# A change to a kernel

A Trainium2 kernel in Tile. Each change is traced through the code before it is run; then its result is given, and at the end why.

## The inputs

From the reference program:

~~~python
D_MODEL = 1024
BATCH = 1
SEQ = 256
DEPTH = 2
N_BRANCH = 4
MIX_W = D_MODEL // N_BRANCH
HEAD_DIM = 64
CONV_A_K = 31
NA_HEADS = MIX_W // HEAD_DIM
NA_ROWS = 8
NA_COLS = 16
GRID_W = 64
DIL_HEADS = MIX_W // HEAD_DIM
DIL_PAIRS = ((128, 1), (512, 4), (2048, 16))
SWA_Q_HEADS = MIX_W // HEAD_DIM
SWA_KV_HEADS = SWA_Q_HEADS // 2
SWA_WINDOW = 128
Q_BLOCK = 128
ROPE_THETA = 500000.0
ROPE_DIMS = HEAD_DIM // 4
D_FF = 2816
FFN_CONV_K = 3
EPS = 1e-6
NEG_INF = -1e30
IN_SIZES = (
    N_BRANCH * D_MODEL,
    2 * MIX_W,
    3 * NA_HEADS * HEAD_DIM,
    3 * DIL_HEADS * HEAD_DIM,
    SWA_Q_HEADS * HEAD_DIM,
    2 * SWA_KV_HEADS * HEAD_DIM,
)
N_IN = sum(IN_SIZES)
IN_SPLITS = [int(s) for s in np.cumsum(IN_SIZES)[:-1]]
CTX_LEN = 256
N_MOD = 9
D_MIX = 1024
F_GROUPS = 4
F_GROUP_DIM = 64
F_W = F_GROUPS * F_GROUP_DIM
CONV_HEADS = 4
CONV_HEAD_DIM = 64
CONV_W = CONV_HEADS * CONV_HEAD_DIM
CONV_K = 3
MLA_HEADS = 8
QK_NOPE = 64
QK_ROPE = 32
V_DIM = 64
OFF_F = 0
def setup_inputs(seed=0):
    out = dict(first_inputs(seed))
    for name, value in second_inputs(seed + 1).items():
        if name != "x":
            out[name + "_2"] = value
    return out
def setup_inputs(seed=0):
    import zlib
    import numpy as np
    out = dict(_drawn_inputs(seed))
    spreads = {}
    factors = {'g_mix': 3.826,
     'gate_b': 8.0,
     'a_conv_b': 5.487,
     'a_ln_g': 4.441,
     'a_ln_b': 8.0,
     'na_qn': 8.0,
     'na_kn': 8.0,
     'na_rpb': 3.624,
     'dil_qn': 8.0,
     'dil_kn': 8.0,
     'swa_qn': 8.0,
     'swa_kn': 8.0,
     'swa_sink': 8.0,
     'g_ffn': 2.687,
     'ffn_conv_b': 5.36,
     'ctx_2': 5.291,
     'ffn1_norm_2': 8.0,
     'mix_norm_2': 7.998,
     'q_norm_2': 64.0,
     'w_uq_2': 2.941,
     'kv_norm_2': 64.0,
     'ffn2_norm_2': 64.0,
     'final_norm_2': 8.162}
    for name, (base, spread) in spreads.items():
        noise = np.random.default_rng([zlib.crc32(name.encode()), seed]).standard_normal(out[name].shape)
        drawn = base * np.exp(spread * noise) if base else spread * noise
        out[name] = __import__('jax').numpy.asarray(drawn.astype(out[name].dtype))
    for name, factor in factors.items():
        out[name] = (out[name] * factor).astype(out[name].dtype)
    return out
~~~

## The kernel

This version passes the check below. Parts that the changes do not touch are left out, as marked.

~~~python
import math
from contextlib import ExitStack
import numpy as np
import concourse.bass as bass
import concourse.tile as tile
from concourse import mybir
from concourse.masks import make_identity
F32 = mybir.dt.float32
F32R = mybir.dt.float32r
BF16 = mybir.dt.bfloat16
AF = mybir.ActivationFunctionType
ALU = mybir.AluOpType
AX = mybir.AxisListType
P = 128
D = 1024
KD = 8
T = 256
DFF = 2816
KF = DFF // P
HF = KF // 2
LAYERS = 2
NU = 2
CHUNKS = ((0, 8), (8, 15), (15, 22))
EPS = 1e-6
NEG = -1e30
ATT_SCALE = 96.0 ** -0.5
_C1 = {}
_C2 = {}
def _columns(table, widths):
    o = 0
    for name, n in widths:
        table[name] = (o, n)
        o += n
    return o
# ... lines 35 to 37 left out
NF = 176
# ... lines 39 to 41 left out
def _cols(v):
    return v.reshape(-1, P).T
def _wtiles(w, cols):
    k, n = w.shape
    return w.reshape(k // P, P, n // cols, cols).transpose(2, 1, 0, 3)
def _qk_gain(g, rope):
    a = np.array(g, np.float32)
    if rope:
        a[:16] = 1.0
    return np.concatenate([a, a])
# ... lines 52 to 67 left out
    def ups(wu):
        pairs = wu.reshape(LAYERS, D, 2, KF, P).transpose(0, 1, 3, 2, 4).reshape(LAYERS, D, 2 * DFF)
        return np.stack([_wtiles(pairs[l], P) for l in range(LAYERS)])
    def downs(wd):
        return wd.reshape(LAYERS, 2, HF, P, KD, P).transpose(0, 1, 4, 3, 2, 5)
    o["w1u"] = ups(f["w_up"])
    o["w1d"] = downs(f["w_down"])
    def downs2(wd):
        return wd.reshape(LAYERS, KF, P, KD, P).transpose(0, 3, 2, 1, 4)
# ... lines 77 to 97 left out
    def put(t, table, name, l, v):
        s, n = table[name]
        t[l, :, s:s + n] = v
# ... lines 101 to 170 left out
class Net:
    def __init__(self, tc, ctx, aps, out):
        self.tc, self.nc, self.ctx, self.a, self.out = tc, tc.nc, ctx, aps, out
        pool = lambda name, bufs=1, **kw: ctx.enter_context(tc.tile_pool(name=name, bufs=bufs, **kw))
        self.const = pool("const")
        self.big = pool("big")
        self.psum = pool("psum", 8, space=bass.MemoryType.PSUM)
        self.mods = []
        self.hold = -1
        self.p_second = None
        self.nid = 0
        self.phase = ""
        self.gt = {}
    def nm(self, s):
        self.nid += 1
        return f"{self.phase}{s}{self.nid}"
    def t(self, tag, shape, bufs, dt=F32, pool=None):
        return (pool or self.big).tile(shape, dt, tag=tag, bufs=bufs, name=self.nm(tag))
    def ps(self, tag="ps", bufs=4):
        return self.psum.tile([P, 512], F32, tag=tag, bufs=bufs, name=self.nm(tag))
    def psc(self):
        return self.ps("sc", 2)
    def ptp(self):
        return self.ps("tp", 2)
    def f1(self):
        return self.t("f1", [P, 256], 4)
    def nq(self):
        return self.t("nq", [P, 256], 2)
    def f2(self):
        if self.p_second:
            return self.t("f2", [P, 512], 3, pool=self.p_second)
        return self.t("f2", [P, 512], 4, pool=self.p_first)
    def r4(self, *shape, more=False):
        if more:
            x = self.t("r4b", [P, 1028], 8, F32R, pool=self.p_second)
        else:
            x = self.t("r4", [P, 1028], 15, F32R)
        n = 1
        for v in shape:
            n *= v
        x = x[:, :n]
        if shape:
            names = "abcd"[:len(shape)]
            x = x.rearrange(f"p ({' '.join(names)}) -> p {' '.join(names)}",
                            **{n: s for n, s in zip(names[1:], shape[1:])})
        return x
    def raw(self, src):
        a, b = src.shape[1:]
        x = self.t("raw", [P, 1024], 4)[:, :a * b].rearrange("p (a b) -> p a b", a=a)
        self.nc.sync.dma_start(x, src)
        return x
    def weights(self, src, raw=None):
        a, b = src.shape[1:]
        x = self.raw(src) if raw is None else raw
        hi = self.t("whi", [P, 1024], 4, F32R)[:, :a * b].rearrange("p (a b) -> p a b", a=a)
        lo = self.t("wlo", [P, 1024], 4, F32R)[:, :a * b].rearrange("p (a b) -> p a b", a=a)
        if self.hold == 0:
            with self.tc.issue_after(self.root[0].ins), self.tc.issue_after(self.root[1].ins):
                self.split = self.parts(hi, lo, x)[1]
        else:
            self.split = self.parts(hi, lo, x)[1]
        self.hold -= 1
        return hi, lo
    def weights_half(self, src):
        x = self.raw(src)
        w = self.t("wm", [P, D], 2, F32R).rearrange("p (h a b) -> p h a b", h=2, a=4)
        self.parts(w[:, 0], w[:, 1], x)
        return w[:, 0], w[:, 1]
    def parts(self, hi, lo, src):
        act = self.nc.scalar.copy(hi, src)
        return act, self.nc.vector.tensor_tensor(lo, src, hi, ALU.subtract)
    def mm3(self, ps, L, R, st, sp, skip=False):
        mm = self.nc.tensor.matmul
        mm(ps, L[0], R[0], start=st, stop=False, skip_group_check=skip)
        mm(ps, L[0], R[1], start=False, stop=False, skip_group_check=skip)
        mm(ps, L[1], R[0], start=False, stop=sp, skip_group_check=skip)
# ... lines 247 to 259 left out
    def norm_fin(self, st, w=256, f=1.0):
        nc = self.nc
        ps = self.ptp()[:, :w]
        nc.tensor.matmul(ps, self.ones, st["S"], start=True, stop=False)
        nc.tensor.matmul(ps, self.ones, st["q"], start=False, stop=True)
        return self.rsqrt(ps, w, f)
    def rsqrt(self, ps, w, f=1.0):
# ... lines 267 to 279 left out
    def setup(self):
        nc, c = self.nc, self.const
        self.ident = c.tile([P, P], F32, name="ident")
        make_identity(nc, self.ident)
        self.ones = c.tile([P, P], F32, name="ones")
        nc.vector.memset(self.ones, 1.0 / D)
        self.eps_sq = c.tile([P, 1], F32, name="eps_sq")
        nc.vector.memset(self.eps_sq, 1.0 / EPS ** 2)
        self.eps = c.tile([P, 1], F32, name="eps")
        nc.scalar.activation(self.eps, self.eps_sq, AF.Abs_reciprocal_sqrt)
        self.xs = c.tile([P, KD, T], F32, name="xs")
        gx = c.tile([P, 32], F32, name="gx")
# ... lines 292 to 322 left out
        self.M = [[[c.tile([P, 24], F32, name=f"M{l}{s}{i}") for i in range(3)] for s in range(2)] for l in range(LAYERS)]
        self.A, self.B, self.G = {}, {}, {}
    def setup_later(self):
# ... lines 326 to 329 left out
        self.pf = c.tile([P, LAYERS, NF], F32, name="pf")
        nc.sync.dma_start(self.pf, p1[:, :, 0:NF])
        self.p2 = c.tile([P, LAYERS, N2], F32, name="p2")
        nc.sync.dma_start(self.p2, self.a["p2"].rearrange("l p n -> p l n"))
        self.cond = c.tile([P, 2, D], F32, name="cond")
# ... lines 335 to 352 left out
    def ctx_root(self):
        st = {}
        for i in range(2):
            x = self.raw(self.a["cT"][:, 4 * i:4 * i + 4, :])
            for j in range(4):
                self.norm_add(st, 4 * i + j, KD, x[:, j, :])
        self.Rc = self.t("Rc", [P, T], 1, pool=self.const)
        self.nc.vector.tensor_copy(self.Rc, self.norm_fin(st))
    def warm(self, after):
        x = self.t("warm", [P, 1], 2, pool=self.const)
        with self.tc.issue_after(after.ins):
            self.nc.scalar.activation(x, self.eps_sq, AF.Abs_reciprocal_sqrt)
        self.eps = x
    def c1(self, l, name, i, n=1):
        o = _C1[name][0] + i
        return self.pf[:, l, o:o + n] if o < NF else self.p1[:, l, o - NF:o - NF + n]
    def c2(self, l, name, i, n=1):
        o, _ = _C2[name]
        return self.p2[:, l, o + i:o + i + n]
    def queue_mods(self):
        for l in range(LAYERS):
            for step in range(3):
                for j in range(24):
                    for s in range(1 if l == 1 and 24 * step + j >= 40 else 2):
                        self.mods.append((l, step, j, s))
    def mod_step(self, n, upto=(LAYERS,)):
        nc = self.nc
        with self.tc.issue_after(self.split.ins):
            while n and self.mods and self.mods[0] < upto:
                n -= 1
                l, step, j, s = self.mods.pop(0)
                if s == 0:
                    self.wm = self.t("wm", [P, D], 2)
                    nc.sync.dma_start(self.wm, self.a["wm"][l, 24 * step + j])
                junk = self.t("junk", [P, D], 1, BF16)
                nc.vector.scalar_tensor_tensor(junk, self.wm, 1.0, self.cond[:, s, :], ALU.mult, ALU.mult,
                                               accum_out=self.M[l][s][step][:, j:j + 1])
    def mod_in(self, l, step):
# ... lines 391 to 393 left out
        for s in range(2):
# ... lines 395 to 397 left out
            M = self.M[l][s][step]
            nc.vector.tensor_tensor(self.BB[:, :, s], M[:, 0:8], self.c2(l, "b_mod", 24 * step, 8), ALU.add)
            A = self.t("MA", [P, 8], 4, pool=self.p_second)
# ... lines 401 to 403 left out
    def mod_out(self, l, step):
        nc = self.nc
        self.mod_step(999, (l, step, 24))
        for s in range(2):
            if s == 1 and l == 1 and step >= 1:
                continue
            G = self.t("MG", [P, 8], 4, pool=self.p_second)
            nc.vector.tensor_tensor(G, self.M[l][s][step][:, 16:24], self.c2(l, "b_mod", 24 * step + 16, 8), ALU.add)
            if step != 1:
                nc.vector.tensor_scalar(G, G, 0.5, None, ALU.mult)
            self.G[s] = G
    def mod_gate(self, l, step, d):
        self.mod_step(999, (l, step, 17 + d))
        if d == 0:
            for s in range(2):
                self.G[s] = self.t("MG", [P, 8], 4, pool=self.p_second)
        for s in range(2):
            self.nc.vector.tensor_scalar(self.G[s][:, d:d + 1], self.M[l][s][step][:, 16 + d:17 + d],
                                         self.c2(l, "b_mod", 24 * step + 16 + d), 0.5, ALU.add, ALU.mult)
    def h1(self, gain, R):
        nc = self.nc
        for k in range(KD):
            if k % 2 == 0:
                pair = self.r4(2, 2, T)
            f = self.f1()
            nc.vector.scalar_tensor_tensor(f, self.xs[:, k, :], gain[:, k:k + 1], R, ALU.mult, ALU.mult)
            self.parts(pair[:, k % 2, 0, :], pair[:, k % 2, 1, :], f)
            yield pair[:, k % 2, 0, :], pair[:, k % 2, 1, :]
    def add_x(self, st, d, ps, f=1.0):
        last = self.nc.vector.scalar_tensor_tensor(self.xs[:, d, :], ps, f, self.xs[:, d, :], ALU.mult, ALU.add)
        self.norm_add(st, d, KD, self.xs[:, d, :])
        if self.gain is not None:
            self.gained(d)
        return last
    def gained(self, d):
        if d == 0:
            self.pre = []
        if d % 2 == 0:
            self.pair = self.r4(2, 2, T)
        hi, lo = self.pair[:, d % 2, 0, :], self.pair[:, d % 2, 1, :]
        g = self.gain[:, d:d + 1]
        self.nc.scalar.activation(hi, self.xs[:, d, :], AF.Copy, scale=g)
        self.nc.vector.scalar_tensor_tensor(lo, self.xs[:, d, :], g, hi, ALU.mult, ALU.subtract)
        self.pre.append((hi, lo))
    def mix1(self, l, R):
        nc, a = self.nc, self.a
        big = self.p_first
# ... lines 451 to 454 left out
        def rope_tables():
            if l == 0:
                self.rope1 = self.t("rope1", [P, 2, 2, 16], 1, pool=big)
                nc.sync.dma_start(self.rope1, a["rope1"])
            g16 = self.f2()[:, :448].rearrange("p (a b c) -> p a b c", a=2, b=14)
            nc.sync.dma_start(g16, a["g16"][l])
            for tt in range(2):
                for cs in range(2):
                    nc.vector.tensor_tensor(rt[:, tt, cs], g16[:, cs],
                                            self.rope1[:, tt, cs, :].unsqueeze(1).to_broadcast([P, 14, 16]), ALU.mult)
        self.phase = "qkv"
        QK = [[self.t("gt", [P, 4 * T], 4, pool=big)[:, :n].rearrange("p (a b) -> p a b", b=64) for n in (1024, 384)]
              for _ in range(2)]
        V = [self.t("V1", [P, 640], 2, pool=big) for _ in range(2)]
# ... lines 469 to 493 left out
        def to_heads(i):
            self.phase = "tr"
            ps = self.ptp()[:, :T]
            for tt in range(2):
                x = QK[tt][i // 8][:, 2 * (i % 8):2 * (i % 8) + 2, :].rearrange("p a b -> p (a b)")
                nc.tensor.transpose(ps[:, tt * P:tt * P + P], x, self.ident)
            g = self.c1(l, "qkg", i)
            hi, lo = pairs[i // 2][:, i % 2, 0, :], pairs[i // 2][:, i % 2, 1, :]
            nc.scalar.activation(hi, ps, AF.Copy, scale=g)
            nc.vector.scalar_tensor_tensor(lo, ps, g, hi, ALU.mult, ALU.subtract)
            qkT[i] = (hi, lo)
# ... lines 505 to 507 left out
        for c in range(4):
# ... lines 509 to 513 left out
            for q in range(4):
                W = first[q] if q < len(first) else self.weights(a["w1q"][l, c, q])
# ... lines 516 to 555 left out
        Y = {}
# ... lines 557 to 567 left out
        def work(k):
            if 0 <= k < len(heads):
                next(heads[k])
        def more(n):
            for _ in range(n):
                if fill:
                    fill.pop(0)()
                if conv:
                    with self.tc.issue_after(self.split.ins):
                        next(conv, None)
        for slot in range(len(heads) + 2):
# ... lines 579 to 594 left out
        for _ in conv:
# ... lines 596 to 614 left out
    def load_next(self):
        self.first = [self.weights(x) for x in self.next]
    def norm_end(self, st, cols=False):
        self.hold = 0
        R = self.norm_fin(st)
        if cols:
            root = self.root
            self.cols = self.token_root(st)
            self.root = root
        return R
    def token_root(self, st):
        nc = self.nc
        ps = self.ptp()[:, :2]
        for tt in range(2):
            c = slice(tt * P, tt * P + P)
            nc.tensor.matmul(ps[:, tt:tt + 1], st["S"][:, c], self.ones[:, 0:1], start=True, stop=False)
            nc.tensor.matmul(ps[:, tt:tt + 1], st["q"][:, c], self.ones[:, 0:1], start=False, stop=True)
        return self.rsqrt(ps, 2)
    def times(self, src, h, n=T, bank=None):
        W = src if isinstance(src, tuple) else self.weights(src)
        ps = (bank or self.ps)()[:, :n]
        for k in range(KD):
            self.mm3(ps, (W[0][:, k, :], W[1][:, k, :]), h[k], k == 0, k == KD - 1)
        return ps
# ... lines 639 to 655 left out
    def conv(self, l, us, Y):
# ... lines 657 to 671 left out
        ps = self.ptp()[:, :T]
        nc.tensor.matmul(ps, self.ones, y[0], start=True, stop=False)
        nc.tensor.matmul(ps, self.ones, y[1], start=False, stop=True)
# ... lines 675 to 682 left out
        ps = self.ptp()[:, :T]
        nc.tensor.matmul(ps, self.ones, sq[0], start=True, stop=False)
        nc.tensor.matmul(ps, self.ones, sq[1], start=False, stop=True)
        yield
        self.phase = "co"
        R = self.rsqrt(ps, T, 4.0)
# ... lines 689 to 704 left out
    def heads1(self):
        yt = self.r4(2, 2, T)
        return [(yt[:, j, 0, :], yt[:, j, 1, :]) for j in range(2)], yt
    def attend1(self, l, kind, p, qkT, V, yt):
        nc = self.nc
        big = self.p_first
# ... lines 711 to 752 left out
        PT = self.t("r4", [P, 1028], 15)[:, :1024].rearrange("p (a b c) -> p a b c", a=2, b=2)
# ... lines 754 to 764 left out
        py = self.ptp()[:, :T]
# ... lines 766 to 773 left out
    def values(self, py, V, PT):
        n = len(V)
        for kt in range(n):
            for e in range(2):
                d = slice(64 * e, 64 * e + 64)
                self.nc.tensor.matmul(py[d, :], V[kt][:, d], PT[e][kt], start=kt == 0, stop=kt == n - 1)
    def gates(self, l, n, h):
        nc = self.nc
        def unit(d):
            self.phase = f"g{n}"
            if d % 4 == 0:
                self.gt[n, d // 4] = self.t("gt", [P, 4 * T], 4, pool=self.p_first).rearrange("p (a b) -> p a b", a=4)
            ps = self.times(self.a["w1g"][l, 8 * n + d], h)
            nc.scalar.activation(self.gt[n, d // 4][:, d % 4, :], ps, AF.Tanh, scale=0.5,
                                 bias=self.g["hb", l][:, 8 * n + d:8 * n + d + 1])
        return [lambda d=d: unit(d) for d in range(KD)]
    def branch(self, l, n, Y, mixed):
        nc = self.nc
        W = {}
        def unit(c, j):
# ... lines 794 to 805 left out
            else:
                tmp = self.f2().rearrange("p (a b) -> p a b", a=2)
                nc.vector.scalar_tensor_tensor(tmp, gt, 1.0, ps, ALU.add, ALU.mult)
                nc.vector.tensor_tensor(m, m, tmp, ALU.add)
        return [lambda c=c, j=j: unit(c, j) for c in range(2) for j in range(2)]
    def ffn1(self, l, R):
        nc, a = self.nc, self.a
# ... lines 813 to 816 left out
        W = self.weights(a["w1u"][l, 2])
# ... lines 818 to 820 left out
        for j in range(KF):
            if j % 2 == 0:
                pair = self.r4(2, 2, T)
            us = []
            for i in range(2):
                if j:
                    ps = self.times(W if 2 * j + i == 2 else a["w1u"][l, 2 * j + i], h)
                else:
                    ps = self.f1()
                    nc.vector.tensor_tensor(ps, first[i], R, ALU.mult)
                if l == 1 and j % 3 == 2 and i == 0:
                    self.mod_step(1, (0, 0, 16))
                c = KF * i + j
                u = self.f1()
                nc.scalar.activation(u, ps, AF.Identity, bias=self.c1(l, "fb", c), scale=self.c1(l, "fw", 44 + c))
                nc.vector.scalar_tensor_tensor(u[:, 1:T], ps[:, 0:T - 1], self.c1(l, "fw", c), u[:, 1:T],
                                               ALU.mult, ALU.add)
                nc.vector.scalar_tensor_tensor(u[:, 0:T - 1], ps[:, 1:T], self.c1(l, "fw", 88 + c), u[:, 0:T - 1],
                                               ALU.mult, ALU.add)
                us.append(u)
            s = self.f1()
            act = nc.scalar.activation(s, us[0], AF.Silu)
            if l == 0 and j == 8:
                with self.tc.issue_after(act.ins):
                    nc.scalar.activation(self.cond, self.cond, AF.Silu)
            nc.vector.tensor_tensor(s, s, us[1], ALU.mult)
            self.parts(pair[:, j % 2, 0, :], pair[:, j % 2, 1, :], s)
            g.append((pair[:, j % 2, 0, :], pair[:, j % 2, 1, :]))
        st = {}
        self.phase = "dn"
        for d in range(KD):
            if l == 1 and d == 5:
                self.mod_in(0, 0)
                for k in range(5):
                    self.ahead(0, k, 0)
            ps = self.ps()[:, :T]
            for half in range(2):
                for k0, k1 in ((0, 6), (6, 11)):
                    W = self.weights(a["w1d"][l, half, d, :, k0:k1, :])
                    if k0 == 0 and (l == 0 or d < 4):
                        self.mod_step(1, (0, 0, 16))
                    if l == 1 and d in (5, 6):
                        k = 4 * (d - 5) + 2 * half + (k0 > 0)
                        with self.tc.issue_after(self.split.ins):
                            self.ahead(1, k, 0)
                    for k in range(k0, k1):
                        kk = half * HF + k
                        self.mm3(ps, (W[0][:, k - k0, :], W[1][:, k - k0, :]), g[kk], kk == 0, kk == KF - 1)
            if d == KD - 1:
                self.load_next()
            self.add_x(st, d, ps)
            if l == 1 and d >= 5:
                self.ahead(0, d, 0)
            if d == 5:
                self.warm(st["sq"])
        return self.norm_end(st, l == 0)
    def h2(self, s, R, x, k):
        nc = self.nc
        X = (self.xs, self.cs)[s]
        c = slice(s * T, s * T + T)
        f = self.f1()
        nc.vector.scalar_tensor_tensor(f, X[:, k, :], self.A[s][:, k:k + 1], R, ALU.mult, ALU.mult)
        b = self.B[s][:, k:k + 1]
        nc.scalar.activation(x[:, 0, c], f, AF.Identity, bias=b)
        nc.vector.scalar_tensor_tensor(x[:, 1, c], f, b, x[:, 0, c], ALU.add, ALU.subtract)
    def streams(self, Rs, ss, xs, third):
        for s in ss:
            for k in range(KD):
                if k == 5 and s == 0:
                    W = self.weights(third)
                self.h2(s, Rs[s], xs[k], k)
        return W
    def ahead(self, s, d, n4):
        nc = self.nc
        if d == 0 and s == 0:
            self.pre2 = {}
        if d not in self.pre2:
            x = self.r4(1028, more=d >= n4)
            self.pre2[d] = [[x[:, o:o + n] for o in (b, b + n)] for b, n in ((0, T + 2), (516, T))]
        if s == 0:
            b = [y[:, T:T + 2] for y in self.pre2[d][0]]
            self.parts(b[0], b[1], self.BB[:, d, :])
        x = [y[:, 0:T] for y in self.pre2[d][s]]
        X = (self.xs, self.cs)[s][:, d, :]
        a = self.A[s][:, d:d + 1]
        nc.scalar.activation(x[0], X, AF.Copy, scale=a)
        nc.vector.scalar_tensor_tensor(x[1], X, a, x[0], ALU.mult, ALU.subtract)
    def firsts(self, ns, more=()):
        Ws = self.first + list(more)
        pairs = []
        for j in range(len(Ws) // 2):
            pss = [self.psc() if j % 2 else self.ps() for _ in range(2)]
            pc = self.ps() if ns == 2 else None
            pss = [x[:, 0:T + 2] for x in pss] + [pc[:, i * T:i * T + T] for i in range(2) if ns == 2]
            pairs.append(pss)
            W = [w if isinstance(w, tuple) else None for w in Ws[2 * j:2 * j + 2]]
            for s, i in [(s, i) for s in range(ns) for i in range(2)] if j == 0 else [(s, i) for i in range(2) for s in range(ns)]:
                if W[i] is None:
                    W[i] = self.weights(Ws[2 * j + i])
                for k in range(KD):
                    self.mm3(pss[2 * s + i], (W[i][0][:, k, :], W[i][1][:, k, :]), self.pre2[k][s], k == 0, k == KD - 1)
        return pairs
    def rooted(self, outs, pss, Rs):
        nc = self.nc
        b = self.t("bs", [P, 4], 2, pool=self.p_second)
        for i in range(2):
            nc.vector.tensor_copy(b[:, 2 * i:2 * i + 2], pss[i][:, T:T + 2])
        for s, R in enumerate(Rs):
            for i in range(2):
                nc.vector.tensor_tensor(outs[i][:, s * T:s * T + T], pss[2 * s + i][:, 0:T], R, ALU.mult)
        return b
    def first_two(self, h):
        W = self.first
        pss = [self.ps()[:, :T] for _ in W]
        for k in range(KD):
            for w, ps in zip(W, pss):
                self.mm3(ps, (w[0][:, k, :], w[1][:, k, :]), h[k], k == 0, k == KD - 1)
        return pss
    def gated_add(self, s, d, ps):
        X = (self.xs, self.cs)[s]
        return self.nc.vector.scalar_tensor_tensor(X[:, d, :], ps, self.G[s][:, d:d + 1], X[:, d, :],
                                                   ALU.mult, ALU.add)
    def sums(self, Rs, more):
        nc = self.nc
        X = (self.xs, self.cs)
        self.B7 = {n: [] for n in ("x1", "x2", "c2", "t1", "t2", "t3", "t4")}
        tiles = (self.r4(1024, more=m) for m in more)
        def h(out, s, k):
            nc.vector.scalar_tensor_tensor(out, X[s][:, k, :], self.A[s][:, k:k + 1], Rs[s], ALU.mult, ALU.mult)
            nc.scalar.activation(out, out, AF.Identity, bias=self.B[s][:, k:k + 1])
        def two(f, a, b):
            x = next(tiles).rearrange("p (a b) -> p a b", a=2)
            self.parts(x[:, 0], x[:, 1], f)
            self.B7[a].append((x[:, 0, :T], x[:, 1, :T]))
            self.B7[b].append((x[:, 0, T:], x[:, 1, T:]))
        for k in range(4):
            c1, t3 = self.f1(), self.f1()
            f, f1 = self.f2(), self.f2()
            h(c1, 1, k)
            h(f[:, T:], 1, k + 4)
            nc.vector.tensor_tensor(t3, f[:, T:], c1, ALU.subtract)
            h(f1[:, :T], 0, k)
            nc.vector.tensor_tensor(f1[:, T:], f1[:, :T], c1, ALU.subtract)
            two(f1, "x1", "t1")
            nc.vector.scalar_tensor_tensor(f[:, :T], f1[:, T:], -1.0, f[:, T:], ALU.mult, ALU.subtract)
            two(f, "t2", "c2")
            f1 = self.f2()
            h(f1[:, :T], 0, k + 4)
            nc.vector.scalar_tensor_tensor(f1[:, T:], f[:, :T], -1.0, f1[:, :T], ALU.mult, ALU.subtract)
            two(f1, "x2", "t4")
            if k % 2 == 0:
                y = next(tiles).rearrange("p (a b) -> p a b", a=4)
            o = 2 * (k % 2)
            self.parts(y[:, o], y[:, o + 1], t3)
            self.B7["t3"].append((y[:, o], y[:, o + 1]))
    def seven(self, gate, up):
        nc = self.nc
        r1, r2 = self.raw(gate), self.raw(up)
        h = slice(0, 4), slice(4, 8)
        s = self.t("es", [P, 1024], 2, pool=self.p_second).rearrange("p (a b) -> p a b", a=8)
        W = {}
        def split(x, a, b=None):
            n = x.shape[1]
            hi, lo = [self.t(t, [P, 1024], 4, F32R)[:, :n * P].rearrange("p (a b) -> p a b", a=n)
                      for t in ("whi", "wlo")]
            self.split = self.parts(hi, lo, x)[1]
            W[a] = hi[:, h[0]], lo[:, h[0]]
            if b:
                W[b] = hi[:, h[1]], lo[:, h[1]]
        add = lambda o, a, b: nc.vector.tensor_tensor(o, a, b, ALU.add)
        split(r1, "11", "12")
        nc.sync.dma_start(s[:, h[1]], up[:, h[0]])
        nc.gpsimd.dma_start(s[:, h[1]], up[:, h[1]], accum_op=ALU.add)
        nc.gpsimd.dma_start(r2[:, h[0]], gate[:, h[0]], accum_op=ALU.add)
        add(s[:, h[0]], s[:, h[1]], r1[:, h[0]])
        split(s, "s2", "s1")
        split(r2, "s3", "22")
        add(r1[:, h[1]], s[:, h[0]], r1[:, h[1]])
        split(r1[:, h[1]], "s4")
        return W
    def product(self, ps, W, B, st, sp):
        for k in range(4):
            self.mm3(ps, (W[0][:, k, :], W[1][:, k, :]), self.B7[B][k], st and k == 0, sp and k == 3, True)
    def begin(self, gate, up):
        nc = self.nc
        u = {"W": self.seven(gate, up)}
        W = u["W"]
        u["r1"] = r1 = self.ps()[:, :T]
        self.product(r1, W["11"], "x1", True, False)
        m1 = self.f1()
        nc.scalar.copy(m1, r1)
        r2 = self.ps()[:, :T]
        self.product(r2, W["12"], "x2", True, True)
        u["y"] = self.f2()
        nc.vector.tensor_tensor(u["y"][:, :T], m1, r2, ALU.add)
        nc.scalar.activation(u["y"][:, :T], u["y"][:, :T], AF.Silu)
        return u
    def middle(self, u, between):
        nc = self.nc
        W, r1 = u["W"], u["r1"]
        self.product(r1, W["s2"], "t2", False, False)
        u["u2"] = self.f1()
        nc.scalar.copy(u["u2"], r1)
        between()
        u["r3"] = r3 = self.psc()[:, :T]
        self.product(r3, W["s1"], "t1", True, False)
        self.product(r1, W["s3"], "t3", False, False)
        u["u3"] = self.f1()
        nc.scalar.copy(u["u3"], r1)
        nc.vector.tensor_tensor(u["u3"], u["u3"], r3, ALU.add)
    def ends(self, u, out):
        nc = self.nc
        W, r1, r3, y = u["W"], u["r1"], u["r3"], u["y"]
        def first():
            self.product(r1, W["22"], "t4", False, True)
            nc.vector.scalar_tensor_tensor(y[:, :T], r1, -1.0, y[:, :T], ALU.mult, ALU.mult)
        def second():
            self.product(r3, W["s4"], "c2", False, True)
            c = y[:, T:]
            nc.vector.tensor_tensor(c, u["u2"], r3, ALU.add)
            nc.scalar.activation(c, c, AF.Silu)
            nc.vector.scalar_tensor_tensor(c, u["u3"], -1.0, c, ALU.mult, ALU.mult)
            self.parts(out[0], out[1], y)
        return [first, second]
    def ffn2s(self, l, step, Rs, tmore, gmore, n4):
        nc, a = self.nc, self.a
        wu, wd = ("w2u1", "w2d1") if step == 0 else ("w2u2", "w2d2")
        X = (self.xs, self.cs)
        self.phase = "f"
        first = self.firsts(2, [a[wu][l, i] for i in range(2, 2 * NU)])
        self.phase = "t"
        self.sums(Rs, tmore)
        out = [{}, {}]
        Rs_in, Rs = Rs, []
        for n, (j0, j1) in enumerate(CHUNKS):
            g, todo = [], []
            self.phase = "up"
            for jj, j in enumerate(range(j0, j1)):
                if j < NU:
                    s, s2 = self.f2(), self.f2()
                    bs = self.rooted((s, s2), first[j], Rs_in)
                    for i in range(2):
                        c = slice(i * T, i * T + T)
                        nc.scalar.activation(s[:, c], s[:, c], AF.Silu, bias=bs[:, i:i + 1])
                        nc.vector.scalar_tensor_tensor(s[:, c], s2[:, c], bs[:, 2 + i:3 + i], s[:, c],
                                                       ALU.add, ALU.mult)
                    x = self.r4(2, 512, more=gmore(jj))
                    self.parts(x[:, 0], x[:, 1], s)
                    g.append((x[:, 0], x[:, 1]))
                    continue
                u = self.begin(a[wu][l, 2 * j], a[wu][l, 2 * j + 1])
                if n or jj >= 6:
                    self.mod_step(1)
                if todo:
                    todo.pop(0)()
                self.middle(u, todo.pop(0) if todo else lambda: None)
                x = self.r4(2, 512, more=gmore(jj))
                g.append((x[:, 0], x[:, 1]))
                todo = self.ends(u, g[-1])
            for f in todo:
                f()
            if n == 2:
                self.mod_in(*((l, 1) if step == 0 else (1, 0)))
            self.phase = "dn"
            for d in range(KD):
                ps = self.ps()
                W = self.weights(a[wd][l, d, :, j0:j1, :])
                if n == 0:
                    self.mod_gate(l, step, d)
                elif n == 1:
                    self.mod_step(2)
                elif d < 5:
                    self.mod_step(1)
                if n == 2 and d == KD - 1:
                    self.load_next()
                for ss in ([[0], [1]] if n == 2 and d == KD - 1 else [[0, 1]]):
                    c = slice(ss[0] * T, (ss[-1] + 1) * T)
                    for k in range(j1 - j0):
                        self.mm3(ps[:, c], (W[0][:, k, :], W[1][:, k, :]), [x[:, c] for x in g[k]],
                                 k == 0, k == j1 - j0 - 1)
                    for s in ss:
                        self.gated_add(s, d, ps[:, s * T:s * T + T])
                        if n == 2:
                            self.norm_add(out[s], d, KD, X[s][:, d, :])
                            self.ahead(s, d, n4)
                            if d == KD - 1:
                                Rs.append(self.norm_end(out[s]))
                if n == 2 and d == 5:
                    self.warm(out[0]["sq"])
        return Rs
    def ffn2(self, l, step, R, nh, ng):
        nc, a = self.nc, self.a
        wu, wd = "w2u2", "w2d2"
        nu = 3
        self.phase = "e"
        first = self.firsts(1, [a[wu][l, i] for i in range(2, 2 * nu)])
        xs = [self.r4(2, 512, more=k >= nh) for k in range(KD)]
        W = self.streams([R], (0,), xs, a[wu][l, 2 * nu])
        h = [(x[:, 0, :T], x[:, 1, :T]) for x in xs]
        out = {}
        for half in range(2):
            g = []
            for jj in range(HF):
                j = half * HF + jj
                if j >= nu:
                    pss = []
                    for i in range(2):
                        pss.append(self.times(W if 2 * j + i == 2 * nu else a[wu][l, 2 * j + i], h))
                        self.mod_step(1)
                s = self.f2()[:, :T]
                if j >= nu:
                    nc.scalar.activation(s, pss[0], AF.Silu)
                    nc.vector.tensor_tensor(s, s, pss[1], ALU.mult)
                else:
                    s2 = self.f2()[:, :T]
                    bs = self.rooted((s, s2), first[j], [R])
                    nc.scalar.activation(s, s, AF.Silu, bias=bs[:, 0:1])
                    nc.vector.scalar_tensor_tensor(s, s2, bs[:, 2:3], s, ALU.add, ALU.mult)
                x = self.r4(2, 512, more=jj >= ng)
                self.parts(x[:, 0, :T], x[:, 1, :T], s)
                g.append((x[:, 0, :T], x[:, 1, :T]))
            if half == 0:
                self.mod_out(l, step)
            for d in range(KD):
                ps = self.ps()[:, :T]
                Ws = []
                for k0, k1 in ((0, 6), (6, 11)):
                    Ws.append((k0, k1, self.weights(a[wd][l, d, :, half * HF + k0:half * HF + k1, :])))
                for k0, k1, W in Ws:
                    for k in range(k0, k1):
                        self.mm3(ps, (W[0][:, k - k0, :], W[1][:, k - k0, :]), g[k], k == 0, k == HF - 1)
                if half == 1 and d:
                    self.turn(d - 1)
                self.gated_add(0, d, ps)
                if half == 1:
                    self.norm_add(out, d, KD, self.xs[:, d, :])
                if half == 1 and d == 5:
                    self.warm(out["sq"])
        self.finish(out)
    def turn(self, d):
        nc = self.nc
        if d == 0:
            self.turned = [[self.ps() if hf else self.psc() for hf in range(2)] for _ in range(2)]
        f = self.f1()
        nc.scalar.activation(f, self.xs[:, d, :], AF.Copy, scale=self.g["fin", 0][:, d:d + 1])
        for tt in range(2):
            ps = self.turned[tt][d // 4]
            nc.tensor.transpose(ps[:, (d % 4) * P:(d % 4) * P + P], f[:, tt * P:tt * P + P], self.ident)
    def finish(self, st):
        nc = self.nc
        R = self.token_root(st)
# ... lines 1172 to 1181 left out
    def lat_sq(self, pss, w):
        st = {}
        for i, ps in enumerate(pss):
            self.norm_add(st, i, len(pss), ps, w)
        return st
    def lat(self, st, pss, g, w):
        nc = self.nc
        n = len(pss)
        R = self.norm_fin(st, w, KD / n)
        out = []
        for i in range(n):
            f = self.f2()[:, :w]
            nc.vector.scalar_tensor_tensor(f, pss[i], g[:, i:i + 1], R, ALU.mult, ALU.mult)
            x = self.r4(2, 512)
            self.parts(x[:, 0, :w], x[:, 1, :w], f)
            out.append((x[:, 0, :w], x[:, 1, :w]))
        return out
    def mix2(self, l, Rs):
        nc, a = self.nc, self.a
        big = self.p_second
        qs = 2 if l == 0 else 1
        NQ = qs * T
# ... lines 1204 to 1209 left out
        W = self.streams(Rs, (0, 1), xs, a["w2i"][l, 2])
        h = [(x[:, 0, :], x[:, 1, :]) for x in xs]
        def proj(c, widths):
            pss = []
            for i, n in enumerate(widths):
                pss.append(self.times(a["w2i"][l, 2 * c + i], [[x[:, :n] for x in y] for y in h], n))
                self.mod_step(1 if c < 4 else 2, (l, 2, 16))
            return pss
# ... lines 1218 to 1220 left out
        bs = self.rooted(pkv, pss, Rs)
# ... lines 1222 to 1233 left out
        K = [self.r4(2, 512, more=True) for _ in range(2)]
# ... lines 1235 to 1240 left out
        F = []
        for i, ps in enumerate(proj(3, (NQ, NQ))):
# ... lines 1243 to 1249 left out
        for j in range(2):
# ... lines 1251 to 1258 left out
            for s in range(qs):
# ... lines 1260 to 1262 left out
                nc.vector.scalar_tensor_tensor(y[:, o:o + T - 1], u[:, o + 1:o + T], w(2), y[:, o:o + T - 1],
                                               ALU.mult, ALU.add)
            us.append(y)
        cvs = []
        for j, ps in enumerate(proj(6, (NQ, NQ))):
            nc.vector.tensor_tensor(us[j], us[j], ps, ALU.mult)
            x = self.r4(2, 512)
            self.parts(x[:, 0, :NQ], x[:, 1, :NQ], us[j])
            cvs.append((x[:, 0, :NQ], x[:, 1, :NQ]))
        FO = self.fourier(F, qs, dd, dn)
        self.phase = "v"
        Wv = self.weights(a["w2kv"][l, 1])
        V = []
        for tt in range(4):
# ... lines 1277 to 1280 left out
            if tt % 2 == 0:
                x = f32("r4", 15)
            V.append(x[:, 512 * (tt % 2):512 * (tt % 2) + 512])
            nc.scalar.copy(V[tt], ps)
        self.phase = "hd"
        PTs = {}
        att = [self.r4(2, 512, more=p < 2) for p in range(4)]
        Q = {}
        W = {}
        def head(hd):
# ... lines 1291 to 1298 left out
            x = K[e]
            self.parts(x[0:64, 0, :], x[0:64, 1, :], W["p"][64 * e:64 * e + 64, :])
            ps = self.ps()[:, :NQ]
            for k in range(3):
                c = slice(e * P, e * P + P)
                self.mm3(ps, (W["q"][0][:, k, c], W["q"][1][:, k, c]), qn[k], k == 0, k == 2)
            f = self.f2()[:, :NQ]
            nc.vector.tensor_tensor(f, ps, rope[:, 0, :NQ], ALU.mult)
            q = self.r4(2, 512, more=True)
            self.parts(q[:, 0, :NQ], q[:, 1, :NQ], f)
            Q[hd] = q
        self.mod_out(l, 1)
        M = FO + cvs + [(x[:, 0, :NQ], x[:, 1, :NQ]) for x in att]
        X = (self.xs, self.cs)
        def fill(d):
            self.phase = "wa"
            if not 0 <= d < KD:
                return
            W = self.weights_half(a["w2o"][l, d, :, 0:4])
            self.mod_step(1, (l, 2, 16))
            ps = self.ps()[:, :NQ]
            for k in range(4):
                self.mm3(ps, (W[0][:, k, :], W[1][:, k, :]), M[k], k == 0, k == 3)
            for s in range(qs):
                self.gated_add(s, d, ps[:, s * T:s * T + T])
        gx = [self.attend2(0, h, Q, K, V, att, PTs) for h in range(8)]
        gc = [self.attend2(1, h, Q, K, V, att, PTs) for h in range(8)] if qs == 2 else []
        def step(g, k):
            if 0 <= k < len(g):
                next(g[k])
        for slot in range(8 + 3):
            self.phase = "hd"
# ... lines 1331 to 1341 left out
        st = [{} for _ in range(qs)]
        Rs = []
        for d in range(KD):
            W = self.weights(a["w2o"][l, d, :, 4:8])
# ... lines 1346 to 1353 left out
            else:
                self.load_next()
                ps = self.ps()
                for s in range(qs):
# ... lines 1358 to 1362 left out
                    self.ahead(s, d, 2)
                    Rs.append(self.norm_end(st[s]))
            if d == 5:
                self.warm(st[0]["sq"])
        return Rs
    def dft(self):
        dd = self.t("es", [P, 1024], 2, F32R, pool=self.p_second)[:, :512].rearrange("p (a b) -> p a b", a=2)
        f = self.f1()
        self.nc.sync.dma_start(f, self.a["dft"][:, 0:256])
        self.parts(dd[:, 0], dd[:, 1], f)
        dn = [self.t("wm", [P, D], 2, F32R).rearrange("p (a b) -> p a b", a=2) for _ in range(2)]
        self.parts(dn[0], dn[1], self.raw(self.a["dft"][:, 256:1280].rearrange("p (a b) -> p a b", a=2)))
        return dd, dn
    def fourier(self, F, qs, dd, dn):
        Z = {}
# ... lines 1378 to 1404 left out
    def attend2(self, s, hd, Q, Ks, V, att, PTs):
        nc = self.nc
        big = self.p_second
# ... lines 1408 to 1439 left out
        if s == 0:
            PT = self.t("wlo" if e else "whi", [P, 1024], 4).rearrange("p (a b) -> p a b", a=4)
# ... lines 1442 to 1449 left out
        else:
            if e == 0:
                PTs["c"] = self.t("r4", [P, 1028], 15)[:, :1024].rearrange("p (a b c) -> p a b c", a=2, b=2)
            PT = PTs["c"][:, e]
            pt = self.ptp().rearrange("p (a b) -> p a b", a=2)
            for qt in range(2):
                for kt in range(nk):
                    nc.tensor.transpose(pt[:, kt, qt * P:qt * P + P], es[qt][:, kt * P:kt * P + P], self.ident)
            nc.scalar.copy(PT, pt)
        PTs[s, hd] = PT
        yield
        if e:
# ... lines 1462 to 1465 left out
            o = slice(s * T, s * T + T)
            self.parts(att[p][:, 0, o], att[p][:, 1, o], py)
        yield
    def run(self):
        self.body()
    def body(self):
# ... lines 1472 to 1474 left out
        with tc.tile_pool(name="first", bufs=1) as big:
            self.p_first = big
            st = {}
            for d in range(KD):
                self.norm_add(st, d, KD, self.xs[:, d, :])
            q0 = lambda l: [a["w1q"][l, 0, q] for q in range(2)]
            two = lambda w, l: [a[w][l, i] for i in range(2)]
            self.early = [self.weights(a["w1q"][0, 1, q]) for q in range(2)]
            R = self.norm_end(st, True)
            self.next = two("w1u", 0)
            R = self.mix1(0, R)
            self.next = q0(1)
            R = self.ffn1(0, R)
            self.next = two("w1u", 1)
            R = self.mix1(1, R)
        with tc.tile_pool(name="second", bufs=1) as big:
            self.p_second = big
            self.cs = big.tile([P, KD, T], F32, name="cs")
            nc.sync.dma_start(self.cs, a["cT"])
            self.next = two("w2u1", 0)
            R = self.ffn1(1, R)
            Rs = [R, self.Rc]
            for l in range(LAYERS):
                self.next = two("w2i", l)
                if l == 0:
                    Rs = self.ffn2s(l, 0, Rs, [False] * 14, lambda jj: jj > 0, 8)
                else:
                    Rs = self.ffn2s(l, 0, Rs, [i >= 7 for i in range(14)], lambda jj: jj == 0, 8)
                self.next = two("w2u2", l)
                Rs = self.mix2(l, Rs)
                if l == 0:
                    self.next = two("w2u1", 1)
                    Rs = self.ffn2s(l, 2, Rs, [False] * 14, lambda jj: True, 8)
                else:
                    self.next = None
                    self.ffn2(l, 2, Rs[0], 8, 7)
def build(arrays):
    import concourse.bacc as bacc
    nc = bacc.Bacc("TRN2", target_bir_lowering=False, num_devices=1)
    aps = {}
    for name, v in arrays.items():
        aps[name] = nc.dram_tensor(f"in_{name}", v.shape, mybir.dt.from_np(v.dtype), kind="ExternalInput").ap()
    out = nc.dram_tensor("out_y", (T, D), F32, kind="ExternalOutput").ap()
    with tile.TileContext(nc) as tc, ExitStack() as ctx:
        Net(tc, ctx, aps, out).run()
    return nc
def kernel(**inputs):
    from concourse.bass_utils import run_bass_kernel_spmd
    arrays = host_arrays(inputs)
    nc = build(arrays)
    r = run_bass_kernel_spmd(nc, [{f"in_{k}": v for k, v in arrays.items()}], core_ids=[0])
    y = r.results[0]["out_y"]
    return y[None]
~~~

## The check

Each version is built for the chip and then run in the instruction-level simulator with its race detector on. The run must end, and the outputs must be finite and agree with the reference within bounds. A version can fail by a data race, a semaphore race, a deadlock, NaN or inf, wrong values, a read of memory that it has not written, or a refusal by the build. The simulator fills memory that was never written with NaN and refuses most reads of bytes that still belong to an earlier tile. Tile gives a tile its slot at its first write; tiles of one tag take their slots in the order in which the code first writes them, while other ready work may be reordered; a deadlock over slots is found when the kernel is built.

## Change 1, to the kernel above

~~~diff
--- before.py
+++ after.py
@@ -19,7 +19,7 @@
 KF = DFF // P
 HF = KF // 2
 LAYERS = 2
-NU = 2
+NU = 3
 CHUNKS = ((0, 8), (8, 15), (15, 22))
 EPS = 1e-6
 NEG = -1e30
@@ -828,8 +828,8 @@
                 else:
                     ps = self.f1()
                     nc.vector.tensor_tensor(ps, first[i], R, ALU.mult)
-                if l == 1 and j % 3 == 2 and i == 0:
-                    self.mod_step(1, (0, 0, 16))
+                if i == 0 and (j % 2 if l == 1 else j > 9):
+                    self.mod_step(1, (0, 0, 24))
                 c = KF * i + j
                 u = self.f1()
                 nc.scalar.activation(u, ps, AF.Identity, bias=self.c1(l, "fb", c), scale=self.c1(l, "fw", 44 + c))
@@ -858,7 +858,7 @@
                 for k0, k1 in ((0, 6), (6, 11)):
                     W = self.weights(a["w1d"][l, half, d, :, k0:k1, :])
                     if k0 == 0 and (l == 0 or d < 4):
-                        self.mod_step(1, (0, 0, 16))
+                        self.mod_step(1, (0, 0, 24))
                     if l == 1 and d in (5, 6):
                         k = 4 * (d - 5) + 2 * half + (k0 > 0)
                         with self.tc.issue_after(self.split.ins):
@@ -945,34 +945,34 @@
         X = (self.xs, self.cs)
         self.B7 = {n: [] for n in ("x1", "x2", "c2", "t1", "t2", "t3", "t4")}
         tiles = (self.r4(1024, more=m) for m in more)
-        def h(out, s, k):
-            nc.vector.scalar_tensor_tensor(out, X[s][:, k, :], self.A[s][:, k:k + 1], Rs[s], ALU.mult, ALU.mult)
-            nc.scalar.activation(out, out, AF.Identity, bias=self.B[s][:, k:k + 1])
-        def two(f, a, b):
-            x = next(tiles).rearrange("p (a b) -> p a b", a=2)
+        def h(s, k):
+            f = self.f2().rearrange("p (a b) -> p a b", a=2)
+            for i in range(2):
+                nc.scalar.activation(f[:, i, :], X[s][:, k + 4 * i, :], AF.Copy, scale=self.A[s][:, k + 4 * i:k + 4 * i + 1])
+            nc.vector.tensor_tensor(f, f, Rs[s].unsqueeze(1).to_broadcast([P, 2, T]), ALU.mult)
+            for i in range(2):
+                nc.scalar.activation(f[:, i, :], f[:, i, :], AF.Identity, bias=self.B[s][:, k + 4 * i:k + 4 * i + 1])
+            return f
+        def two(f, *names):
+            x = next(tiles).rearrange("p (h a b) -> p h a b", h=2, a=2)
             self.parts(x[:, 0], x[:, 1], f)
-            self.B7[a].append((x[:, 0, :T], x[:, 1, :T]))
-            self.B7[b].append((x[:, 0, T:], x[:, 1, T:]))
+            for i, n in enumerate(names):
+                self.B7[n].append((x[:, 0, i, :], x[:, 1, i, :]))
         for k in range(4):
-            c1, t3 = self.f1(), self.f1()
-            f, f1 = self.f2(), self.f2()
-            h(c1, 1, k)
-            h(f[:, T:], 1, k + 4)
-            nc.vector.tensor_tensor(t3, f[:, T:], c1, ALU.subtract)
-            h(f1[:, :T], 0, k)
-            nc.vector.tensor_tensor(f1[:, T:], f1[:, :T], c1, ALU.subtract)
-            two(f1, "x1", "t1")
-            nc.vector.scalar_tensor_tensor(f[:, :T], f1[:, T:], -1.0, f[:, T:], ALU.mult, ALU.subtract)
-            two(f, "t2", "c2")
-            f1 = self.f2()
-            h(f1[:, :T], 0, k + 4)
-            nc.vector.scalar_tensor_tensor(f1[:, T:], f[:, :T], -1.0, f1[:, :T], ALU.mult, ALU.subtract)
-            two(f1, "x2", "t4")
+            x, c = h(0, k), h(1, k)
+            two(x, "x1", "x2")
+            t = self.f2().rearrange("p (a b) -> p a b", a=2)
+            nc.vector.tensor_tensor(t[:, 0], x[:, 0], c[:, 0], ALU.subtract)
+            nc.vector.tensor_tensor(t[:, 1], c[:, 1], c[:, 0], ALU.subtract)
+            two(t, "t1", "t3")
+            nc.vector.scalar_tensor_tensor(c[:, 0], t[:, 0], -1.0, c[:, 1], ALU.mult, ALU.subtract)
+            two(c, "t2", "c2")
             if k % 2 == 0:
-                y = next(tiles).rearrange("p (a b) -> p a b", a=4)
-            o = 2 * (k % 2)
-            self.parts(y[:, o], y[:, o + 1], t3)
-            self.B7["t3"].append((y[:, o], y[:, o + 1]))
+                y = next(tiles).rearrange("p (a h b) -> p a h b", a=2, h=2)
+            t4 = self.f1()
+            nc.vector.scalar_tensor_tensor(t4, c[:, 0], -1.0, x[:, 1], ALU.mult, ALU.subtract)
+            self.parts(y[:, k % 2, 0], y[:, k % 2, 1], t4)
+            self.B7["t4"].append((y[:, k % 2, 0], y[:, k % 2, 1]))
     def seven(self, gate, up):
         nc = self.nc
         r1, r2 = self.raw(gate), self.raw(up)
@@ -1048,6 +1048,8 @@
         X = (self.xs, self.cs)
         self.phase = "f"
         first = self.firsts(2, [a[wu][l, i] for i in range(2, 2 * NU)])
+        if self.mods and self.mods[0][3]:
+            self.mod_step(1)
         self.phase = "t"
         self.sums(Rs, tmore)
         out = [{}, {}]
@@ -1069,8 +1071,7 @@
                     g.append((x[:, 0], x[:, 1]))
                     continue
                 u = self.begin(a[wu][l, 2 * j], a[wu][l, 2 * j + 1])
-                if n or jj >= 6:
-                    self.mod_step(1)
+                self.mod_step(1 + (n > 0 and jj % 2))
                 if todo:
                     todo.pop(0)()
                 self.middle(u, todo.pop(0) if todo else lambda: None)
@@ -1089,7 +1090,7 @@
                     self.mod_gate(l, step, d)
                 elif n == 1:
                     self.mod_step(2)
-                elif d < 5:
+                elif d < 6:
                     self.mod_step(1)
                 if n == 2 and d == KD - 1:
                     self.load_next()
@@ -1315,7 +1316,6 @@
             if not 0 <= d < KD:
                 return
             W = self.weights_half(a["w2o"][l, d, :, 0:4])
-            self.mod_step(1, (l, 2, 16))
             ps = self.ps()[:, :NQ]
             for k in range(4):
                 self.mm3(ps, (W[0][:, k, :], W[1][:, k, :]), M[k], k == 0, k == 3)
@@ -1504,7 +1504,7 @@
                 Rs = self.mix2(l, Rs)
                 if l == 0:
                     self.next = two("w2u1", 1)
-                    Rs = self.ffn2s(l, 2, Rs, [False] * 14, lambda jj: True, 8)
+                    Rs = self.ffn2s(l, 2, Rs, [i == 13 for i in range(14)], lambda jj: jj < 7, 8)
                 else:
                     self.next = None
                     self.ffn2(l, 2, Rs[0], 8, 7)
~~~

### Trace

1. The hunks, in order.
   - `NU = 2` becomes 3: `firsts` takes six weight blocks instead of four, so it fills a third group of PSUM banks (tag `ps`). Its weights use `raw`, `whi`, `wlo`.
   - `ffn1`: more `mod_step` calls and the bound (0,0,24) in both places. Touches `wm`, `junk`, `cond`, `M`.
   - `sums`: rewritten `h` and `two`; tags `f2`, `f1`, `r4`, `r4b`; `t4` replaces `t3` in the half-filled tile `y`.
   - `ffn2s`: one conditional `mod_step` after `firsts`, different counts per `begin`, `d < 6`.
   - `mix2.fill`: one `mod_step` removed.
   - `body`: for layer 0 step 2, `tmore` puts tile 13 in `r4b`; `gmore` is `jj < 7`.

2. PSUM in `firsts` with `ns == 2`. Tag `ps` has 4 slots, `sc` 2. Pair 0 takes two `ps` and `pc`: 3. Pair 1 takes two `sc` and one `ps` for `pc`: 4 in all. Pair 2 takes three more `ps`, so it needs pair 0's slots back. Those are released by `rooted(..., first[0], ...)`, which stands in the code after `sums`. Is there a cycle? `rooted` for j=0 reads only pair 0 and `Rs_in`, but it writes `s, s2 = self.f2(), self.f2()`, and these come after the `f2` tiles of `sums` in tag order. So `sums` must be able to write its `f2` tiles and free two of their slots without pair 2, and the rest hangs on the r4 tags.

3. Slots for the 14 tiles of `sums` while `pre2` is still held by pair 2.
   - Layer 0 step 0: `ffn1` calls `ahead(..., 0)`, so `pre2` is 8 of 8 in `r4b`. `tmore` is all False: 14 of 15 `r4`. g[0] is `r4` (`jj > 0` false): 15.
   - Layer 0 step 2: `mix2` calls `ahead(s, d, 2)`: 2 in `r4`, 6 in `r4b`. The new list gives 13 in `r4`, making 15, and one in `r4b`, making 7; g[0] in `r4b` makes 8. With the old list it would have been 2+14 = 16, one more than the 15 slots; the last hunk removes that.
   - Layer 1 step 0: `ahead(..., 8)` gives 8 in `r4`; tiles 0..6 make 15; seven in `r4b`, then g[0] makes 8.
   
   In each case `sums` completes, j=0 is rooted, pair 2 runs, and `pre2` is released, after which g[1] gets its slot.

4. Can the three `f2` slots carry `sums`? Per k: x, c, t, three tiles live. The next x needs one of these three slots back; x(k)'s last reader is the `t4` line, which waits for c, t and an `f1` slot (4 of them). `two(t)` and `two(c)` have their r4 slots. No new `f2` tile is first written before that point. For j=0, 1, 2 afterwards, `s2` is freed by its last read and `s` by `parts`; j=1's `s` may wait for g[1], leaving two slots for j=2. `bs` has 2 slots, and j=2's waits only for j=0's Silu and product.

5. Weights in `firsts`: six pairs through 4 `whi`/`wlo` slots. The fifth needs the first block's matmuls of pair 0, which have no dependency on pair 2. The `pc` bank holds two groups, i=0 and i=1. For j=2 the order is i outer, s inner, so group (s=1,i=0) runs all 8 k before (s=1,i=1) starts. The Trainium skill on PSUM says a start clears the bits of the whole bank but not the data, so a finished group keeps its sums.

6. Arithmetic of `sums`. New x holds x1 = block k and x2 = block k+4, as `k + 4 * i` gives. t[0] = x1−c1, the old t1; t[1] = c2−c1, the old t3. `c[:, 0]` becomes −t1−c2, the old t2, and it is written after both reads of c[0] through t. t4 = −t2−x2, as before. Names: ("x1","x2"), ("t1","t3"), ("t2","c2") match indices 0 and 1. Each list gets its entry once per k, in order. Is every half of `y` written? For k=0 index 0, for k=1 index 1, each with hi and lo, and readers use just those slices.

7. Shapes and operands. `r4(1024)` splits as 2·2·256 = 1024; `parts` sees [P,2,256] on all three operands. `Rs[s].unsqueeze(1).to_broadcast([P, 2, T])` is a source with step 0, the form used for `rope1`. The ScalarE ops take [P,1] scales and biases, as ACTIVATE does; all operands are in SBUF. Tile count: even k takes 4, odd k takes 3: 14, equal to the lists. Multiplying by A first and R second is the old order; the first product only moves to ScalarE.

8. `mod_step` in `ffn1`. Does it read `cond` before its Silu? For l=0 the condition is j > 9, while Silu on `cond` is traced at j == 8, so the read follows in trace and Tile orders it. `self.split` exists from the weights. Counts: layer 0 gives 12+16 = 28, layer 1 gives 11+8 = 19, total 47 of the 48 entries of step 0. The next entry is then (0,0,23,1), which reuses `self.wm`.

9. The new line `if self.mods and self.mods[0][3]` takes that entry: 48. It reads the still-held `self.wm`, whose load and s=0 product come earlier. Its edge is to the last split of `firsts`, which step 5 showed free of pair 2. In `ffn2s`: 5 + 10 + 16 + 10 + 6 = 47, so 95. `1 + (n > 0 and jj % 2)` is 1 or 2, an integer. `mod_gate` still forces its columns with 999 up to (l, step, 17+d), so no M column is read early.

10. The removed call in `fill`. It only brought products forward; `mod_gate` and `mod_out` (and, presumably, partly left out `mod_in`) demand what they read. Could a half-done pair hold one `wm` slot across the eight `weights_half` tiles? Those tiles need one slot at a time, and the language's scheduler takes slots from a free pool, so one held slot leaves the other turning. The exact parity there depends on left-out `proj` calls and the `dft` call site. Nothing printed closes a cycle.

11. Later r4 use in layer 0 step 2. Chunk 0: g 0..6 in `r4b` plus sums tile 13 = 8; g 7 in `r4`, after `pre2` frees 2. Chunks 1 and 2: seven g in `r4b`, waiting for the earlier chunk's down products, which come first in code and need none of the new g. In chunk 2's down phase `ahead(..., 8)` wants 8 `r4`; the sums tiles there have had their last use in `ends`. Layer 1 step 0 then finds `r4b` free once the last down product is done, which `Rs` needs anyway.

12. Weighing. No fault was found in values or coverage. The riskiest new access is pair 2's write into pair 0's `ps` banks before `rooted` in code order. It closes because `sums` fits exactly: `[i == 13 for i in range(14)]` gives 15 `r4` and 8 `r4b` with g[0]. What remains is the `wm` slot use in left-out parts of `mix2`, a possible deadlock only. The forecast is a pass.

Verdict before the run: it passes the check (chance of passing: 80 in 100).

### Result

The version passed the check.

## Why change 1 passed

A near version deadlocked:

~~~text
DeadlockException: Deadlock detected!
Tile upes1911_11380 (needed by I-11385, InstDMACopy from kernel.py::995) is waiting for a slot of tag 'es' of pool 'second' (bufs=2); all of that tag's slots are held by tes1883_11266, tes1890_11297.
Tile twm1878_11233 (needed by I-11242, InstActivation from kernel.py::950) is waiting for a slot of tag 'wm' of pool 'big' (bufs=2); all of that tag's slots are held by dnwm1772_10396, twm1877_11232.
Tile upf21898_11329 (needed by I-11334, InstTensorTensor from kernel.py::930) is waiting for a slot of tag 'f2' of pool 'second' (bufs=3); all of that tag's slots are held by tf21884_11277, tf21891_11308, upf21897_11328.
[cut]
~~~

From that version to this one:

~~~diff
--- before.py
+++ after.py
@@ -946,35 +946,32 @@
         self.B7 = {n: [] for n in ("x1", "x2", "c2", "t1", "t2", "t3", "t4")}
         tiles = (self.r4(1024, more=m) for m in more)
-        def h(f, s, k):
+        def h(s, k):
+            f = self.f2().rearrange("p (a b) -> p a b", a=2)
             for i in range(2):
-                nc.scalar.activation(f[:, i, :], X[s][:, k + i, :], AF.Copy, scale=self.A[s][:, k + i:k + i + 1])
+                nc.scalar.activation(f[:, i, :], X[s][:, k + 4 * i, :], AF.Copy, scale=self.A[s][:, k + 4 * i:k + 4 * i + 1])
             nc.vector.tensor_tensor(f, f, Rs[s].unsqueeze(1).to_broadcast([P, 2, T]), ALU.mult)
             for i in range(2):
-                nc.scalar.activation(f[:, i, :], f[:, i, :], AF.Identity, bias=self.B[s][:, k + i:k + i + 1])
-        def two(name, f):
+                nc.scalar.activation(f[:, i, :], f[:, i, :], AF.Identity, bias=self.B[s][:, k + 4 * i:k + 4 * i + 1])
+            return f
+        def two(f, *names):
             x = next(tiles).rearrange("p (h a b) -> p h a b", h=2, a=2)
             self.parts(x[:, 0], x[:, 1], f)
-            self.B7[name] += [(x[:, 0, i, :], x[:, 1, i, :]) for i in range(2)]
-        xf = [self.t("wm", [P, D], 2).rearrange("p (a b) -> p a b", a=4) for _ in range(2)]
-        for k in (0, 2):
-            for i in range(2):
-                h(xf[i][:, k:k + 2], 0, 4 * i + k)
-                two(("x1", "x2")[i], xf[i][:, k:k + 2])
-        for k in (0, 2):
-            c = self.t("es", [P, 1024], 2, pool=self.p_second).rearrange("p (h a b) -> p h a b", h=2, a=2)
-            c1, c2 = c[:, 0], c[:, 1]
-            for i in range(2):
-                h(c[:, i], 1, 4 * i + k)
+            for i, n in enumerate(names):
+                self.B7[n].append((x[:, 0, i, :], x[:, 1, i, :]))
+        for k in range(4):
+            x, c = h(0, k), h(1, k)
+            two(x, "x1", "x2")
             t = self.f2().rearrange("p (a b) -> p a b", a=2)
-            x1, x2 = [f[:, k:k + 2] for f in xf]
-            nc.vector.tensor_tensor(t, x1, c1, ALU.subtract)
-            two("t1", t)
-            nc.vector.scalar_tensor_tensor(t, t, -1.0, c2, ALU.mult, ALU.subtract)
-            two("t2", t)
-            nc.vector.tensor_tensor(c1, c2, c1, ALU.subtract)
-            two("t3", c1)
-            two("c2", c2)
-            nc.vector.scalar_tensor_tensor(c2, t, -1.0, x2, ALU.mult, ALU.subtract)
-            two("t4", c2)
+            nc.vector.tensor_tensor(t[:, 0], x[:, 0], c[:, 0], ALU.subtract)
+            nc.vector.tensor_tensor(t[:, 1], c[:, 1], c[:, 0], ALU.subtract)
+            two(t, "t1", "t3")
+            nc.vector.scalar_tensor_tensor(c[:, 0], t[:, 0], -1.0, c[:, 1], ALU.mult, ALU.subtract)
+            two(c, "t2", "c2")
+            if k % 2 == 0:
+                y = next(tiles).rearrange("p (a h b) -> p a h b", a=2, h=2)
+            t4 = self.f1()
+            nc.vector.scalar_tensor_tensor(t4, c[:, 0], -1.0, x[:, 1], ALU.mult, ALU.subtract)
+            self.parts(y[:, k % 2, 0], y[:, k % 2, 1], t4)
+            self.B7["t4"].append((y[:, k % 2, 0], y[:, k % 2, 1]))
     def seven(self, gate, up):
         nc = self.nc
@@ -1052,4 +1049,6 @@
         self.phase = "f"
         first = self.firsts(2, [a[wu][l, i] for i in range(2, 2 * NU)])
+        if self.mods and self.mods[0][3]:
+            self.mod_step(1)
         self.phase = "t"
         self.sums(Rs, tmore)
@@ -1506,5 +1505,5 @@
                 if l == 0:
                     self.next = two("w2u1", 1)
-                    Rs = self.ffn2s(l, 2, Rs, [False] * 14, lambda jj: True, 8)
+                    Rs = self.ffn2s(l, 2, Rs, [i == 13 for i in range(14)], lambda jj: jj < 7, 8)
                 else:
                     self.next = None
~~~

The tightest place is `sums`, whose `f2` tiles must be written before `rooted` can return pair 0's banks. With `NU = 3`, `firsts` asks for seven `ps` tiles on four slots, and `rooted` takes its `f2` tiles after those of `sums`. So no tile of `sums` may wait for something traced later that itself waits for that tile.

The near version broke this through `wm`. By the trace's count `ffn1` runs 28 + 19 = 47 products, so one `self.wm` still owes its `s == 1` product; it is likely the `dnwm1772_10396` of the message. `xf` wanted both `wm` slots. It got `twm1877_11232`, and `twm1878_11233` waited. The owed product was traced just after the first `begin`, under `issue_after(self.split.ins)`, so behind the last split of `seven`, whose `es` tile `upes1911_11380` waited for the two `c` tiles. Those waited for `x2`, in the missing `xf[1]`. That is a cycle; `f2` was stuck behind it too.

Here `h` takes `f = self.f2()`, so `sums` needs no `wm` or `es` slot, and `if self.mods and self.mods[0][3]:` finishes the owed pair before `sums`. Either edit alone was not run. `[i == 13 for i in range(14)]` fits layer 0 step 2: 2 + 13 = 15 `r4` and 6 + 1 + 1 = 8 `r4b`. The old list gives 16 `r4`; not run alone.

The deciding rule, slots in first-write order and a cycle refused at build, comes from the check and the message. No program of the near version reached a chip.

The trace in hindsight. The forecast was right. Steps 2 to 4 decided it: `sums` needs only `f2`, `f1`, `r4` and `r4b` slots that it can get before pair 2 runs. The 47, 48 and 95 products of steps 8 and 9, the 14 tiles of step 7 and the 15 and 8 slots of step 3 recount correctly. Step 9 counts the owed product but does not say that its held `wm` tile is what a `sums` using `wm` would hang on. Step 10 rested on the left-out `dft` call site and `proj` calls; the pass settles that no slot cycle arises there. Step 10's doubt about the removed call in `fill` is settled too.

To carry over. When a rewritten stage takes scratch from a tag shared with a work queue, check whether the queue stops mid-pair there: a tile that still owes a read traced later keeps its slot, and a stage that needs every slot of the tag can then close a cycle.
